# A change to a kernel

A Trainium2 kernel in raw Bass. Each change is traced through the code before it is run; then its result is given, and at the end why.

## The inputs

From the reference program:

~~~python
D_MODEL = 1024
BATCH = 1
SEQ = 256
DEPTH = 1
DEC_BATCH = 8
DEC_SEQ = 8
PAST_LEN = 2048
PAGE_SIZE = 128
HEAD_DIM = 64
N_Q_HEADS = 8
N_KV_HEADS = 2
GROUP = N_Q_HEADS // N_KV_HEADS
ATTN_WIDTH = N_Q_HEADS * HEAD_DIM
KV_WIDTH = N_KV_HEADS * HEAD_DIM
WINDOW = 128
ROPE_THETA = 500000.0
ROPE_DIM = HEAD_DIM // 4
CONV_WIDTH = D_MODEL - ATTN_WIDTH
CONV_K = 31
MIX_WIDTH = ATTN_WIDTH + CONV_WIDTH
IN_WIDTH = ATTN_WIDTH + 2 * KV_WIDTH + 2 * CONV_WIDTH
N_EXPERTS = 32
TOP_K = 4
D_FF = D_MODEL
SWIGLU_LIMIT = 7.0
SWIGLU_ALPHA = 1.702
MOE_BLOCK = 256
RMS_EPS = 1e-5
LN_EPS = 1e-5
kernel_name = "hymba_swa_sink_conformer_conv_moe_step"
_drawn_inputs = setup_inputs
def setup_inputs(seed: int = 0) -> dict:
    key = jax.random.key(seed)
    ks = jax.random.split(key, 24)
    f32 = jnp.float32
    nrm = lambda k, shape, s: jax.random.normal(k, shape, f32) * s
    return {
        "x_prompt": nrm(ks[0], (BATCH, SEQ, D_MODEL), 1.0),
        "x_sample": nrm(ks[1], (DEC_BATCH, DEC_SEQ, D_MODEL), 1.0),
        "cache_k": nrm(ks[2], (DEPTH, DEC_BATCH, WINDOW, N_KV_HEADS, HEAD_DIM), 1.0),
        "cache_v": nrm(ks[3], (DEPTH, DEC_BATCH, WINDOW, N_KV_HEADS, HEAD_DIM), 1.0),
        "state_conv": nrm(ks[4], (DEPTH, DEC_BATCH, CONV_K - 1, CONV_WIDTH), 0.5),
        "attn_norm_g": 1.0 + nrm(ks[5], (DEPTH, D_MODEL), 0.01),
        "w_in": nrm(ks[6], (DEPTH, D_MODEL, IN_WIDTH), D_MODEL ** -0.5),
        "attn_sinks": nrm(ks[7], (DEPTH, N_Q_HEADS), 0.5),
        "conv_w": nrm(ks[8], (DEPTH, CONV_K, CONV_WIDTH), CONV_K ** -0.5),
        "conv_b": nrm(ks[9], (DEPTH, CONV_WIDTH), 0.01),
        "conv_ln_g": 1.0 + nrm(ks[10], (DEPTH, CONV_WIDTH), 0.01),
        "conv_ln_b": nrm(ks[11], (DEPTH, CONV_WIDTH), 0.01),
        "w_out": nrm(ks[12], (DEPTH, MIX_WIDTH, D_MODEL), MIX_WIDTH ** -0.5),
        "ffn_norm_g": 1.0 + nrm(ks[13], (DEPTH, D_MODEL), 0.01),
        "router_w": nrm(ks[14], (DEPTH, D_MODEL, N_EXPERTS), D_MODEL ** -0.5),
        "router_b": nrm(ks[15], (DEPTH, N_EXPERTS), 0.01),
        "w1": nrm(ks[16], (DEPTH, N_EXPERTS, D_MODEL, 2 * D_FF), D_MODEL ** -0.5),
        "b1": nrm(ks[17], (DEPTH, N_EXPERTS, 2 * D_FF), 0.01),
        "w2": nrm(ks[18], (DEPTH, N_EXPERTS, D_FF, D_MODEL), D_FF ** -0.5),
        "b2": nrm(ks[19], (DEPTH, N_EXPERTS, D_MODEL), 0.01),
        "final_norm_g": 1.0 + nrm(ks[20], (D_MODEL,), 0.01),
    }
def setup_inputs(seed=0):
    import zlib
    import numpy as np
    out = dict(_drawn_inputs(seed))
    spreads = {}
    factors = {'attn_sinks': 8.0, 'b1': 8.0, 'b2': 8.0, 'final_norm_g': 5.882}
    for name, (base, spread) in spreads.items():
        noise = np.random.default_rng([zlib.crc32(name.encode()), seed]).standard_normal(out[name].shape)
        drawn = base * np.exp(spread * noise) if base else spread * noise
        out[name] = __import__('jax').numpy.asarray(drawn.astype(out[name].dtype))
    for name, factor in factors.items():
        out[name] = (out[name] * factor).astype(out[name].dtype)
    return out
~~~

## The kernel

This version passes the check below. Parts that the changes do not touch are left out, as marked.

~~~python
from contextlib import ExitStack
import concourse.bass as bass
from concourse import mybir
F32 = mybir.dt.float32
U32 = mybir.dt.uint32
I32 = mybir.dt.int32
ALU = mybir.AluOpType
ACT = mybir.ActivationFunctionType
AX = mybir.AxisListType
P = 128
D = 1024
KD = D // P
NT = 3
TOK = 320
# ... lines 15 to 17 left out
NS = 8
W = 128
HD = 64
G = 4
CW = 512
CJ = CW // P
TAPS = 31
# ... lines 25 to 34 left out
ORDER = (2, 0, 1)
# ... lines 36 to 60 left out
T_SINK, T_PAR, T_N = 124, 148, 176
# ... lines 62 to 64 left out
def tables():
# ... lines 66 to 94 left out
    scale = HD ** -0.5
# ... lines 96 to 114 left out
def hybrid_step(nc, x_prompt, x_sample, cache_k, cache_v, state_conv, small_rows, states, keys, w_ug, w_qkv, w_out,
                router_w, router_b, w1, b1, w2, b2, final_norm_g, consts, aconsts,
                y_prompt, y_sample, nk_p, nv_p, nc_p, nk_old, nk_new, nv_old, nv_new, nc_old, nc_new, h_dram):
    with ExitStack() as ctx:
        def sb(name, shape, dt=F32):
            return ctx.enter_context(nc.sbuf_tensor(name, shape, dt))
        def sem(name):
            return ctx.enter_context(nc.semaphore(name))
        def bc(ap, n):
            return ap.unsqueeze(len(ap.shape)).to_broadcast([*ap.shape, n])
        WA = sb("WA", [P, 16384])
        WB = sb("WB", [P, 16384])
        W2 = sb("W2", [P, 8192])
        w1buf = [WA[:, :].rearrange("p (c n) -> p c n", c=4),
# ... lines 129 to 147 stand in the diff
        q_sb = c3[:, 0:1280].rearrange("p (g t) -> p g t", g=G)
        rq_sb = c3[:, 1280:2560].rearrange("p (g t) -> p g t", g=G)
        krt = c3[:, 2560:2560 + 192].rearrange("p (n i h d) -> p n i h d", n=4, i=NT, h=2)
# ... lines 151 to 155 left out
        XT = W2B[:, 0:3072].rearrange("p (k t) -> p k t", k=KD)
        hTr = W2B[:, 3072:4096].rearrange("p (k t) -> p k t", k=KD)
        X = W2B[:, 4096:7168].rearrange("p (i n) -> p i n", i=NT)
        mixT = XT
# ... lines 160 to 168 left out
        par = small_in[:, T_PAR:T_N]
        cwT = small_in[:, 0:T_SINK].rearrange("p (j t) -> p j t", j=CJ)
# ... lines 171 to 175 left out
        ssq, var, std, rstd = (small[:, 3 * n:3 * n + 3] for n in range(4))
        idle, eps = small[:, 152:153], small[:, 153:154]
        mx, nm, sd, rs, den = (small[:, 16 + 24 * n:40 + 24 * n].rearrange("p (g r) -> p g r", g=6) for n in range(5))
        stats = sb("stats", [P, NT, 6])
        mv = sb("mv", [P, NT, 2])
# ... lines 181 to 217 left out
        fin = WA[:, 0:3072].rearrange("p (i n) -> p i n", i=NT)
        junk = WA[:, 6144:9216].rearrange("p (i n) -> p i n", i=NT)
        gfin = WA[:, 12288:13312]
        gfin2 = WA[:, 13312:13824]
        pair = WA[:, 13824:13952]
        PS = ctx.enter_context(nc.psum_tensor("PS", [P, 8, 512], F32))
        KVP = PS[:, 0:2, :].rearrange("p b n -> p (b n)")[:, 0:768].rearrange("p (i n) -> p i n", i=NT)
        ident_in, consts_in, aconsts_in, small_rows_in, st_in = sem("ident_in"), sem("consts_in"), sem("aconsts_in"), sem("small_rows_in"), sem("st_in")
        x_in = [sem(f"x_in{i}") for i in range(NT)]
        caches_in, late_in = sem("caches_in"), sem("late_in")
# ... lines 228 to 238 stand in the diff
                 "res_ok pick_ok xg_done xg_ok cnt_ok oh_ok ohm_ok rhs_ok route_ok stab_ok tab_done tab_ok gt_tp gt_ok vec act pool").split()
        S = {n: sem(n) for n in names}
        conv_step = [sem(f"conv_step{j}") for j in range(CJ)]
# ... lines 242 to 266 stand in the diff
        def chunk_of(k):
            return 2 * (k % 2) + k // 2 % 2
        PT_ORDER = [(0, 0), (1, 0), (2, 0), (2, 1), (3, 0), (3, 1), (4, 0), (5, 0)]
# ... lines 270 to 277 left out
        def turned_p(eng, copy, n):
            eng.wait_ge(S["pt_done"], n + 2 if n in (2, 4) else n + 1)
# ... lines 280 to 284 left out
        UG = [(6, 7), (2, 3), (4, 5), (3, 4)]
# ... lines 286 to 290 left out
        def _(sp):
# ... lines 292 to 294 left out
            for c in range(4):
                if c == 3:
                    sp.dma_start(c3[:, 2048:2048 + CJ * NB * CTX], states).then_inc(st_in, 16)
                sp.dma_start(WB[:, 2048 * c:2048 * c + 2048], w_ug[:, 2048 * c:2048 * c + 2048]).then_inc(ug_in[c], 16)
            sp.dma_start(C[:, P:C_N], consts[:, P:C_N]).then_inc(consts_in, 16)
            for c in range(2):
                sp.dma_start(WB[:, 8192 + 3072 * c:11264 + 3072 * c], w_qkv[:, 3072 * c:3072 * c + 3072]).then_inc(qkv_in, 16)
# ... lines 302 to 309 left out
            for h in range(2):
                sp.dma_start(wout[64 * h:64 * h + 64, G:KD, :],
                             w_out[0, 256 * h:256 * h + 256, :].rearrange("(g d) n -> d g n", g=G)).then_inc(wout_in, 16)
            sp.dma_start(wout[:, 0:G, :], w_out[0, 512:1024, :].rearrange("(j p) n -> p j n", p=P)).then_inc(wout2_in, 16)
# ... lines 314 to 318 left out
            sp.wait_ge(S["ug_done"], CJ)
# ... lines 320 to 323 left out
            sp.wait_ge(S["an_ok"], 2 * CJ)
            sp.dma_start(nc_p, hTr[:, 0, 0:CJ * CTX]).then_inc(new_out, 16)
            sp.dma_start(nc_new, hTr[:, 1:3, :].rearrange("p k t -> p (k t)")).then_inc(new_out, 16)
            sp.wait_ge(S["conv_ok"], CJ)
            load_w1(sp, 0, 0, range(2))
            sp.wait_ge(S["zt_tp"], NT)
            load_w1(sp, 0, 0, range(2, 3))
# ... lines 331 to 342 stand in the diff
                sp.dma_start(b2q[E * q:E * q + E, :], b2[0, :, 512 * n:512 * n + 512]).then_inc(b2_in, 16)
            sp.dma_start(sel_ids, consts[:, C_SEL:C_SEL + TPAD]).then_inc(sel_in, 16)
            sp.wait_ge(S["cnt_ok"], 3)
            with sp.Fori(0, E // 2 - 1) as i:
                for u in range(2):
                    end = sp.value_load(cnt_i[0:1, bass.ds(2 * i + (E + u + 1), 1)], min_val=1, max_val=MAXB - 2)
# ... lines 349 to 355 stand in the diff
            sp.wait_ge(w1_used[3], end)
            sp.dma_start(gfin, final_norm_g.partition_broadcast(P)).then_inc(tail_in, 16)
            for n in range(2):
# ... lines 359 to 370 left out
        def _(act):
            step = [0]
            def own(ins):
                step[0] += 1
                ins.then_inc(S["act"], 1)
                act.wait_ge(S["act"], step[0])
            act.dma_start(ident, consts[:, 0:P]).then_inc(ident_in, 16)
            act.dma_start(small_in, small_rows).then_inc(small_rows_in, 16)
            act.wait_ge(S["pads"], 2)
            act.activation(idle, eps, ACT.Sqrt)
            for n, i in enumerate(ARRIVE):
                act.wait_ge(x_in[i], 16)
                cols = 1024 if n < 2 else HEADC
                act.activation(c2[:, 384:384 + cols], X[:, i, 0:cols], ACT.Square, accum_out=ssq[:, i:i + 1]).then_inc(S["ssq_ok"], 1)
                if n == 2:
                    act.wait_ge(S["var_ok"], 1)
                act.wait_ge(S["ssq_ok"], n + 1)
                act.activation(std[:, i:i + 1], ssq[:, i:i + 1], ACT.Sqrt, scale=1.0 / D,
                               bias=eps if n < 2 else var[:, i:i + 1]).then_inc(S["std_ok"], 1)
            act.wait_ge(S["rb_tp"], 2)
            act.copy(rstd_row[:, 0::2, :], PS[:, 6, 0:2 * P].rearrange("p (i t) -> p i t", i=2)).then_inc(S["rb_ok"], 1)
            act.wait_ge(S["rb_tp"], 3)
            act.copy(rstd_row[:, 1, :], PS[:, 7, 0:P]).then_inc(S["rb_ok"], 1)
            act.wait_ge(st_in, 16)
            for j in range(CJ):
                act.copy(aW[:, j, PROMPT // NS:STRIPS, 0:CTX], st_all[:, j]).then_inc(S["st_ok"], 1)
            def spread(j):
                row = aP[:, j, :]
# ... lines 399 to 404 stand in the diff
                    act.wait_ge(S["a_ok"], j - 1)
                act.activation(sg[:, j % 2, :], PS[:, UG[j][1], 0:TOK], ACT.Sigmoid).then_inc(S["sg_ok"], 1)
                spread(j)
# ... lines 408 to 441 left out
            act.wait_ge(S["ug_done"], CJ)
            act.wait_ge(S["a_ok"], CJ - 2)
            act.activation(sg[:, 1, :], PS[:, UG[3][1], 0:TOK], ACT.Exp, scale=-1.0).then_inc(S["sg_ok"], 1)
# ... lines 445 to 448 left out
            act.copy(mixT[:, 0:G, 0:W], PS[:, LATE, :].rearrange("p (g t) -> p g t", g=G)).then_inc(S["o_ok"], 1)
# ... lines 450 to 452 left out
            act.copy(mixT[:, 0:G, W:2 * W], PS[:, 1, :].rearrange("p (g t) -> p g t", g=G)).then_inc(S["o_ok"], 1)
            act.wait_ge(S["o_done"], 6)
            for q in range(2):
                t0 = PROMPT + 32 * q
# ... lines 457 to 464 stand in the diff
                    act.activation(mixT[:, G + j, P * i:P * i + tile_rows(i)], PS[:, LB[i], P * j:P * j + tile_rows(i)], ACT.Silu,
                                   scale=par[:, 12 + j:13 + j], bias=par[:, 16 + j:17 + j]).then_inc(S["mixc_ok"], 1)
            for n, i in enumerate(ORDER):
# ... lines 468 to 470 left out
                act.activation(std[:, i:i + 1], var[:, i:i + 1], ACT.Sqrt).then_inc(S["std2_ok"], 1)
            act.wait_ge(S["d_ok"], 1)
            act.activation(ge, ge, ACT.Exp).then_inc(S["ge_ok"], 1)
            i = ORDER[2]
            act.wait_ge(h_out[ORDER[0]], 16)
            act.activation(H[0], X[:, i, :], ACT.Copy, scale=rstd[:, i:i + 1]).then_inc(S["h_ok"], 1)
# ... lines 477 to 484 left out
            for i in range(NT):
                last = act.activation(tok_m[:, :, i, :], ohm[:, :, i, :], ACT.Copy, scale=C[:, C_TK + i:C_TK + i + 1])
# ... lines 487 to 489 left out
            with act.Fori(0, total) as m:
                act.wait_ge(g_ready, m + 1)
                act.activation(sig, gate, ACT.Sigmoid, scale=ALPHA).then_inc(sig_ready, 1)
                for c in range(2):
# ... lines 494 to 500 stand in the diff
            act.activation(junk[:, 2, 0:512], PS[:, LATE, :], ACT.Square, accum_out=ssq[:, 2:3]).then_inc(fssq, 1)
            act.wait_ge(pair_done, 1)
            act.activation(std[:, 2:3], PS[:, GATE, 0:1], ACT.Sqrt, scale=1.0 / D, bias=eps).then_inc(fstd, 1)
            for i in range(2):
# ... lines 505 to 508 left out
                act.activation(std[:, i:i + 1], ssq[:, i:i + 1], ACT.Sqrt, scale=1.0 / D, bias=eps).then_inc(fstd, 1)
        @block.tensor
        def _(pe):
            mm = nc.tensor.matmul
# ... lines 513 to 550 left out
            pe.wait_ge(S["pads"], 2)
            for n, i in enumerate(ARRIVE):
                pe.wait_ge(x_in[i], 16)
                for k in range(KD):
# ... lines 555 to 558 left out
                last.then_inc(S["xt_tp"], 1)
                if n < 2:
                    warm(2)
            for n, i in enumerate(ARRIVE):
                pe.wait_ge(S["rstd_ok"], n + 1)
# ... lines 564 to 578 stand in the diff
            pe.wait_ge(qkv_in, 32)
            pe.wait_ge(S["a_ok"], 1)
            for i in range(2):
                for k in range(KD):
                    mm(KVP[:, i, :], XT[:, k, P * i:P * i + P], w_qkvs[:, k, 512:768], start=(k == 0), stop=(k == KD - 1))
            for k in range(KD):
                for h in range(2):
                    last = mm(KVP[64 * h:64 * h + 64, 2, 0:P], XT[:, k, PROMPT:TOK], w_qkvs[:, k, 512 + P * h:640 + P * h],
                              start=(k == 0), stop=(k == KD - 1))
            last.then_inc(S["kv_done"], 1)
            for g in range(G):
                pe.wait_ge(S["a_ok"], (2 + g) // 2 + 1)
# ... lines 591 to 602 left out
            pe.wait_ge(S["a_ok"], CJ - 1)
            for g in range(G):
                pe.wait_ge(S["rq_ok"], min(g + 2, G))
                mm(PS[:, 3 + g, 0:TOK], C[:, C_ROT:C_ROT + P], rq_sb[:, g, :], start=True, stop=True).then_inc(S["rot_done"], 1)
            pe.wait_ge(S["qT_ok"], G)
            pe.wait_ge(S["kT_ok"], 1)
            pe.wait_ge(caches_in, 16 * 2)
            pe.wait_ge(S["qT_ok"], G)
            for n, (h, R, K, o, bank) in enumerate(GROUPS):
                hp = slice(64 * h, 64 * h + 64)
                if n < 4:
                    blk = n // 2
                    out = PS[:, bank:bank + 2, :].rearrange("p b n -> p (b n)") if blk else PS[:, bank, :]
                    for g in range(G):
                        last = mm(out[:, K * g:K * g + K], qT[hp, g, W * blk:W * blk + W], kT[hp, 0:K], start=True, stop=True)
                else:
                    for q in range(2):
                        for b in range(4):
                            mm(PS[32 * b:32 * b + 32, bank, 192 * q:192 * q + W],
                               qS[hp, 4 * q + b].rearrange("p g t -> p (g t)"),
                               kcT[hp, 4 * q + b, :], start=True, stop=True)
                    for q in range(2):
                        last = mm(PS[:, bank, 192 * q + W:192 * q + 192],
                                  qS[hp, 4 * q:4 * q + 4].rearrange("p b g t -> p (b g t)"),
# ... lines 627 to 632 stand in the diff
            def turn_p(n):
                g, kb = PT_ORDER[n]
                _, R, K, o, _ = GROUPS[g]
                if g in (2, 3):
# ... lines 637 to 661 left out
            def out_projection(i, ks, ns=range(2)):
                for n in ns:
                    for k in ks:
                        last = mm(PS[:, OB[i][n], :], mixT[:, k, P * i:P * i + P], wout[:, (k + G) % KD, 512 * n:512 * n + 512],
                                  start=(k == 0), stop=(k == KD - 1))
                return last
# ... lines 668 to 704 left out
            for n in range(6, 8):
# ... lines 706 to 709 left out
                for q in range(2):
                    mm(PS[hp, LATE, P * q:P * q + P], kv[0:64, 2, P + 64 * h:P + 64 * h + 64],
                       SALL[0:64, o + 256 + P * q:o + 256 + P * q + P], start=True, stop=False, skip_group_check=True)
                    for b in range(4):
                        last = mm(PS[hp, LATE, P * q + 32 * b:P * q + 32 * b + 32], cv_rows[:, 4 * q + b, 64 * h:64 * h + 64],
# ... lines 715 to 718 left out
            pe.wait_ge(S["conv_ok"], CJ - 1)
            turn_conv(range(CJ - 1), ORDER)
            pe.wait_ge(wout_in, 32)
# ... lines 722 to 730 stand in the diff
            pe.wait_ge(b1_in, 16 * 4)
            turn_z(1)
            for j in range(CJ):
                pe.wait_ge(S["mixc_ok"], j + 1)
                last = sample_projection([G + j])
            last.then_inc(S["op_done"], 2)
            turn_z(2)
            conv = range(G, KD)
            pe.wait_ge(S["mixc_ok"], 2 * CJ)
            out_projection(0, conv, [0]).then_inc(S["op_done"], 1)
            pe.wait_ge(S["mixc_ok"], 3 * CJ)
            turn_rows(0)
            out_projection(0, conv, [1]).then_inc(S["op_done"], 1)
            logits(0)
            turn_rows(1)
            out_projection(1, conv, [0]).then_inc(S["op_done"], 1)
            logits(1)
            out_projection(1, conv, [1]).then_inc(S["op_done"], 1)
# ... lines 749 to 801 left out
            def expert(i, u, counted=None):
                nblk, at = counted or counts(2 * i + u)
                with pe.Fori(0, nblk) as b:
# ... lines 805 to 812 left out
                    for c in range(4):
                        pe.wait_ge(w1_in[u][c], 16 * i + 16)
                        for k in range(2):
                            o = SLOTS * (4 * k + 2 * (c % 2) + c // 2)
                            for s in range(2):
                                for n in range(2):
                                    q = 2048 * k + 1024 * s + 512 * n
                                    last = mm(PS[64 * n:64 * n + 64, s, :], xTe[:, o:o + SLOTS],
# ... lines 821 to 825 left out
                    for c in range(2):
                        pe.wait_ge(h_ready, 2 * m + c + 1)
                        for s in range(2):
                            o = 2 * c + s
# ... lines 830 to 843 stand in the diff
                            turn_x()
            expert(0, 0, first)
            turn_gates()
# ... lines 847 to 856 left out
            for i in (2, 0, 1):
                combine([i]).then_inc(acc_done, 1)
                if i == 0:
                    pe.wait_ge(fssq, 1)
                    mm(PS[:, GATE, 0:1], pair, ssq[:, 2:3], start=True, stop=True).then_inc(pair_done, 1)
        @block.vector
        def _(dve):
            v = nc.vector
            step = [0]
            def own(ins):
                step[0] += 1
                ins.then_inc(S["vec"], 1)
                dve.wait_ge(S["vec"], step[0])
            v.memset(X[64:128, 2, :], 0.0).then_inc(S["pads"], 1)
            v.memset(eps, EPS).then_inc(S["pads"], 1)
            v.memset(mv[:, :, :], 1.0)
            v.memset(aP[:, :, 0:CTX], 0.0).then_inc(S["pad_ok"], 1)
            v.memset(XT[:, :, TOK:TPAD], 0.0)
            v.memset(kv[64:128, 2, :], 0.0)
            def inverse(n):
                i = ARRIVE[n]
                dve.wait_ge(S["std_ok"], n + 1)
                v.reciprocal(rstd[:, i:i + 1], std[:, i:i + 1]).then_inc(S["rstd_ok"], 1)
# ... lines 880 to 883 left out
            v.scalar_tensor_tensor(c2[:, 1408 + HEADC:2432], X[:, i, HEADC:1024], 1.0, X[:, i, HEADC:1024], ALU.mult, ALU.mult,
                                   accum_out=small[:, 154:155]).then_inc(S["ssqv_ok"], 1)
            dve.wait_ge(S["ssqv_ok"], 1)
            v.tensor_scalar(var[:, i:i + 1], small[:, 154:155], 1.0 / D, EPS, ALU.mult, ALU.add).then_inc(S["var_ok"], 1)
            inverse(2)
            dve.wait_ge(small_rows_in, 16)
            dve.wait_ge(S["xt_tp"], NT)
            dve.wait_ge(S["rb_ok"], 2)
            for k in range(KD):
                v.scalar_tensor_tensor(XT[:, k, 0:PROMPT].rearrange("p (i t) -> p i t", i=2),
                                       PS[:, k // 4:4:2, P * (k % 4):P * (k % 4) + P], par[:, k:k + 1], rstd_row[:, 0:2, :],
                                       ALU.mult, ALU.mult).then_inc(S["xt_v"], 1)
                v.scalar_tensor_tensor(XT[:, k, PROMPT:TOK], PS[:, 4, 64 * k:64 * k + 64], par[:, k:k + 1], rstd_row[:, 2, 0:64],
                                       ALU.mult, ALU.mult).then_inc(S["xt_v"], 1)
# ... lines 898 to 905 stand in the diff
                up = UG[j][0]
                if j == 3:
                    own(v.tensor_scalar(sg[:, 1, :], sg[:, 1, :], 1e30, 1.0, ALU.min, ALU.add))
                    own(v.reciprocal(sg[:, 1, :], sg[:, 1, :]))
                v.tensor_tensor(aP[:, j, CTX:CTX + PROMPT], PS[:, up, 0:PROMPT], sg[:, j % 2, 0:PROMPT], ALU.mult)
                v.tensor_tensor(aW[:, j, PROMPT // NS:STRIPS, CTX:WIDE], PS[:, up, PROMPT:TOK].rearrange("p (b t) -> p b t", b=NB),
                                sg[:, j % 2, PROMPT:TOK].rearrange("p (b t) -> p b t", b=NB), ALU.mult).then_inc(S["a_ok"], 1)
            def taps(j, t0, t1):
                for t in range(t0, t1):
# ... lines 915 to 924 stand in the diff
                                  (to[:, PROMPT // NS:STRIPS], aW[:, j, PROMPT // NS:STRIPS, t:t + NS]))
                    else:
                        dve.wait_ge(S["wide_ok"], j + 1)
                        pieces = ((to, aW[:, j, :, t:t + NS]),)
                    for dst, src in pieces:
                        if t == 0:
                            last = v.tensor_scalar(dst, src, w, bias, ALU.mult, ALU.add)
                        elif t == 1:
                            last = v.tensor_scalar(dst, src, w, None, ALU.mult)
                        else:
# ... lines 935 to 941 stand in the diff
                v.tensor_tensor(rq_sb[:, g, :], PS[:, 2 + g, 0:TOK], A[:, A_SIN:A_SIN + TOK], ALU.mult)
                v.tensor_tensor(q_sb[:, g, :], PS[:, 2 + g, 0:TOK], A[:, A_COS:A_COS + TOK], ALU.mult).then_inc(S["rq_ok"], 1)
            def turned_q(g):
                dve.wait_ge(S["rot_done"], g + 1)
                v.tensor_tensor(qT[:, g, :], PS[:, 3 + g, 0:PROMPT], q_sb[:, g, 0:PROMPT], ALU.add)
                v.tensor_tensor(qS[:, :, g, :], PS[:, 3 + g, PROMPT:TOK].rearrange("p (b t) -> p b t", b=NB),
                                q_sb[:, g, PROMPT:TOK].rearrange("p (b t) -> p b t", b=NB), ALU.add).then_inc(S["qT_ok"], 1)
            def scores(g):
# ... lines 950 to 952 left out
                if g < 4:
                    src = PS[:, bank:bank + R * K // 512, :].rearrange("p b n -> p (b n)").rearrange("p (r k) -> p r k", r=R)
                    mask = A[:, A_MP + 2 * W - K:A_MP + 2 * W].unsqueeze(1).to_broadcast([P, R, K])
                else:
                    src = PS[:, bank, 0:R * K].rearrange("p (r k) -> p r k", r=R)
                    mask = A[:, A_MS:A_MS + 384].rearrange("p (r k) -> p r k", r=2)
                v.tensor_tensor(s, src, mask, ALU.add).then_inc(S["s_evac"], 1)
# ... lines 960 to 964 left out
            def shares(g):
                h, R, K, o, bank = GROUPS[g]
                dve.wait_ge(S["exp_ok"], g + 1)
                own(v.tensor_tensor(den[:, g, 0:R], rs[:, g, 0:R], sd[:, g, 0:R], ALU.add))
                v.reciprocal(den[:, g, 0:R], den[:, g, 0:R]).then_inc(S["den_ok"], 1)
# ... lines 970 to 973 left out
            gated(0)
            taps(0, 0, 14)
            gated(1)
# ... lines 977 to 989 stand in the diff
            taps(2, 14, 15)
            for g in range(G):
                turned_q(g)
            taps(2, 15, 18)
            scores(0)
            scores(1)
            taps(2, 18, 19)
# ... lines 997 to 1005 left out
            taps(2, 19, 20)
            shares(5)
            taps(2, 20, TAPS)
            gated(3)
            taps(3, 0, TAPS)
            for n, i in enumerate(ORDER):
                t = tile_rows(i)
# ... lines 1013 to 1022 stand in the diff
            def scored(n):
                i = ORDER[n]
                dve.wait_ge(S["lg_done"], n + 1)
                own(v.scalar_tensor_tensor(lg[:, i, :], PS[:, 2, E * i:E * i + E], rstd[:, i:i + 1], rb[:, :], ALU.mult, ALU.add))
            def top(n):
                i = ORDER[n]
                own(v.max(v8[:, i, :], lg[:, i, :]))
                own(v.max_index(i8[:, i, :], v8[:, i, :], lg[:, i, :]))
                own(v.tensor_copy(idf[:, i, :], i8[:, i, 0:TOPK]))
                if i == 2:
                    own(v.tensor_scalar(idf[:, i, :], idf[:, i, :], C[:, C_PAD + i:C_PAD + i + 1], None, ALU.add))
                own(v.tensor_tensor(oh[:, :, i, :], C[:, C_IE:C_IE + E].unsqueeze(1).to_broadcast([P, TOPK, E]),
# ... lines 1035 to 1065 left out
            def scale(n):
# ... lines 1067 to 1069 left out
            def normed(n):
                i = ORDER[n]
                v.tensor_scalar(H[n], X[:, i, :], rstd[:, i:i + 1], None, ALU.mult).then_inc(S["h_ok"], 1)
# ... lines 1073 to 1099 left out
            def gain_x():
                v.tensor_tensor(xTe.rearrange("p (k s) -> p k s", k=KD), PS[:, LIN, :].rearrange("p (k s) -> p k s", k=KD),
                                bc(par[:, 20:28], SLOTS), ALU.mult).then_inc(xT_ready, 1)
# ... lines 1103 to 1155 left out
            def expert(e):
# ... lines 1157 to 1177 left out
                v.tensor_copy(sel, (C[:, C_E32 + 1:C_E32 + 2] if isinstance(e, int) else C[:, bass.ds(e + C_E32 + 1, 1)]).to_broadcast([P, SLOTS])).then_inc(sel_ready, 1)
            dve.wait_ge(h_out[ORDER[2]], 16)
# ... lines 1180 to 1187 left out
            v.scalar_tensor_tensor(fin[:, 2, 0:512], PS[:, LATE, :], rstd[:, 2:3], gfin2, ALU.mult, ALU.mult).then_inc(y_ok, 1)
            for i in range(2):
                dve.wait_ge(fstd, i + 2)
                own(v.reciprocal(rstd[:, i:i + 1], std[:, i:i + 1]))
                v.scalar_tensor_tensor(fin[:, i, :].rearrange("p (h n) -> p h n", h=2), PS[:, OB[i][0]:OB[i][0] + 2, :],
                                       rstd[:, i:i + 1], gfin.rearrange("p (h n) -> p h n", h=2), ALU.mult, ALU.mult).then_inc(y_ok, 1)
        @block.gpsimd
        def _(pool):
            g = nc.gpsimd
            pool.wait_ge(S["ug_done"], 1)
            for src, dst in ((cache_k, nk_old), (cache_v, nv_old)):
                pool.dma_start(dst, src[0, :, NS:W].rearrange("b w h d -> b (w h d)")).then_inc(out_done, 16)
            pool.dma_start(nc_old, state_conv[0, :, NS:CTX, :].rearrange("b t n -> b (t n)")).then_inc(out_done, 16)
# ... lines 1201 to 1211 left out
            for j in range(CJ):
                pool.wait_ge(S["a_ok"], j + 1)
                g.tensor_copy(a_new[:, j, :].rearrange("p (b t) -> p b t", b=NB), aW[:, j, PROMPT // NS:STRIPS, CTX:WIDE]).then_inc(S["an_ok"], 1)
# ... lines 1215 to 1236 left out
            with pool.Fori(0, total) as m:
# ... lines 1238 to 1240 left out
                g.tensor_copy(gcol[:, :], stab[:, bass.ds(m + 2, 1)]).then_inc(turn, 1)
# ... lines 1242 to 1250 left out
def laid_out(inputs):
    import numpy as np
    def columns(a):
        return np.reshape(a, (-1, P)).T
    gains = np.reshape(inputs["ffn_norm_g"], (2, 2, P, 2)).transpose(2, 3, 1, 0).reshape(P, 8)
    taps = np.reshape(inputs["conv_w"], (TAPS, CJ, P)).transpose(2, 1, 0).reshape(P, CJ * TAPS)
    sinks = np.asarray(inputs["attn_sinks"]).reshape(2, G)
# ... lines 1258 to 1260 left out
    for h in range(2):
        sink_rows[:, 4 + h, 0:2] = sinks[h][(np.arange(P) // NS) % G][:, None]
    small_rows = np.concatenate([taps, sink_rows.reshape(P, 24), columns(inputs["attn_norm_g"]), columns(inputs["conv_b"]),
                                 columns(inputs["conv_ln_g"]), columns(inputs["conv_ln_b"]), gains], axis=1)
# ... lines 1265 to 1271 stand in the diff
    import numpy as np
    def window(old, new):
        return np.concatenate([np.reshape(old, (1, NB, W - NS, 2, HD)), np.reshape(new, (1, NB, NS, 2, HD))], axis=2)
    nc_p = np.reshape(out[4], (P, CJ, CTX)).transpose(2, 1, 0).reshape(1, 1, CTX, CW)
    nc_new = np.reshape(out[10], (P, CJ, NB, NS)).transpose(2, 3, 1, 0).reshape(1, NB, NS, CW)
    nc_s = np.concatenate([np.reshape(out[9], (1, NB, CTX - NS, CW)), nc_new], axis=2)
    return (out[0], out[1], np.reshape(out[2], (1, 1, W, 2, HD)), np.reshape(out[3], (1, 1, W, 2, HD)), nc_p,
# ... lines 1279 to 1298 left out
~~~

## The check

Each version is built for the chip and then run in the instruction-level simulator with its race detector on. The run must end, and the outputs must be finite and agree with the reference within bounds. A version can fail by a data race, a semaphore race, a deadlock, NaN or inf, wrong values, a read of memory that it has not written, or a refusal by the build. The simulator fills memory that was never written with NaN and refuses most reads of bytes that still belong to an earlier tile.

## Change 1, to the kernel above

~~~diff
--- before.py
+++ after.py
@@ -129,19 +129,20 @@
                  WB[:, :].rearrange("p (c n) -> p c n", c=4)]
         W2B = sb("W2B", [P, 8192])
         w2buf = [w[:, :].rearrange("p (k n) -> p k n", k=KD) for w in (W2, W2B)]
-        w_ugs = WB[:, 0:KD * 1024].rearrange("p (k n) -> p k n", k=KD)
+        w_ugs = WB[:, 0:KD * 1024].rearrange("p (j k n) -> p j k n", j=CJ, k=KD)
         w_qkvs = WB[:, KD * 1024:KD * 1792].rearrange("p (k n) -> p k n", k=KD)
         cv_rows = WB[:, 15360:16384].rearrange("p (b n) -> p b n", b=NB)
         wout = w2buf[0]
         aP = WA[:, 0:4 * 286].rearrange("p (j t) -> p j t", j=CJ)
         aW = WA[:, 1144:1144 + CJ * STRIPS * WIDE].rearrange("p (j s t) -> p j s t", j=CJ, s=STRIPS)
-        odd = WA[:, 7224:7864].rearrange("p (n t) -> p n t", n=2)
+        odds = [WA[:, 7224 + TOK * n:7224 + TOK * n + TOK].rearrange("p (s t) -> p s t", t=NS) for n in range(2)]
         c2 = WA[:, 8192:12288]
         c3 = WA[:, 12288:16384]
         rstd_row = c2[:, 0:TPAD].rearrange("p (i t) -> p i t", i=NT)
         qT = c2[:, 0:1024].rearrange("p (g t) -> p g t", g=G)
         qS = c2[:, 1024:1280].rearrange("p (b g t) -> p b g t", b=NB, g=G)
         yc = c2[:, 1280:2560].rearrange("p (j t) -> p j t", j=CJ)
+        sums = [yc[:, j, :].rearrange("p (s t) -> p s t", t=NS) for j in range(CJ)]
         kcT = c2[:, 2560:3584].rearrange("p (b n) -> p b n", b=NB)
         kT = c2[:, 3584:3968]
         st_all = c3[:, 2048:2048 + CJ * NB * CTX].rearrange("p (j b t) -> p j b t", j=CJ, b=NB)
@@ -228,11 +229,11 @@
         ug_in = [sem(f"ug_in{c}") for c in range(4)]
         qkv_in, wout_in, wout2_in = (sem(n) for n in ("qkv_in", "wout_in", "wout2_in"))
         w1_in = [[sem(f"w1_in{u}{c}") for c in range(4)] for u in range(2)]
-        w2_in = [[sem(f"w2_in{u}{c}") for c in range(2)] for u in range(2)]
+        w2_in = [[sem(f"w2_in{u}{c}") for c in range(4)] for u in range(2)]
         sel_in, tail_in = sem("sel_in"), sem("tail_in")
         out_done, new_out, y_out = sem("out_done"), sem("new_out"), sem("y_out")
         h_out = [sem(f"h_out{i}") for i in range(NT)]
-        names = ("pads wide_ok rstd_ok st_ok pad_ok ssq_ok ssqv_ok var_ok std_ok xt_tp rb_tp rb_ok xt_v ug_done sg_ok a_ok "
+        names = ("pads first_ok wide_ok rstd_ok st_ok pad_ok ssq_ok ssqv_ok var_ok std_ok xt_tp rb_tp rb_ok xt_v ug_done sg_ok a_ok "
                  "conv_ok kv_done kv_ok q_done rot_done rq_ok qT_ok krot_ok kT_tp kT_ok s_done s_evac nm_ok "
                  "exp_ok den_ok p_ok pa_ok pt_done pt_ok o_done o_ok ln_tp lnv_ok lns_ok z_ok zt_tp mixc_ok "
                  "op_done x2_ok ssq2_ok var2_ok std2_ok h_ok h_tp hT_ok hT_used lg_done lgs_ok d_ok ge_ok m_ok g_ok rk_done an_ok "
@@ -242,25 +243,25 @@
         xg_ready, pool_step, xtp_ready, xT_ready = sem("xg_ready"), sem("pool_step"), sem("xtp_ready"), sem("xT_ready")
         w1_used = [sem(f"w1_used{c}") for c in range(4)]
         g_ready, sig_ready = sem("g_ready"), sem("sig_ready")
-        w2_used = [sem(f"w2_used{c}") for c in range(2)]
+        w2_used = [sem(f"w2_used{c}") for c in range(4)]
         h_ready, htp_ready, hT_ready = sem("h_ready"), sem("htp_ready"), sem("hT_ready")
         sel_ready, y_ready, back_ready, combined = sem("sel_ready"), sem("y_ready"), sem("back_ready"), sem("combined")
         b1_in, vstep, turn, b2_in = (sem(n) for n in ("b1_in", "vstep", "turn", "b2_in"))
         turned, acc_done, pair_done = sem("turned"), sem("acc_done"), sem("pair_done")
         fssq, fstd, y_ok = sem("fssq"), sem("fstd"), sem("y_ok")
         w1_v = w1.rearrange("l e (c p k) n -> p (l e) c (k n)", p=P, k=2)
-        w2_v = w2.rearrange("l e (c p k) n -> p (l e) c (k n)", p=P, k=4)
+        w2_v = w2.rearrange("l e (h p q k) n -> p (l e) h q (k n)", h=2, p=P, q=2)
         h_halves = h_dram.rearrange("t (h n) -> (t h) n", h=2)
         def load_w1(eng, u, e, chunks=range(4)):
             for c in chunks:
                 src = w1_v[:, e, c, :] if isinstance(e, int) else \
                     w1_v[:, bass.ds(e, 1), c, :].rearrange("p o n -> p (o n)")
                 eng.dma_start(w1buf[u][:, c], src).then_inc(w1_in[u][c], 16)
-        def load_w2(eng, u, e, chunks=range(2)):
-            for c in chunks:
-                src = w2_v[:, e, c, :] if isinstance(e, int) else \
-                    w2_v[:, bass.ds(e, 1), c, :].rearrange("p o n -> p (o n)")
-                eng.dma_start(w2buf[u][:, 4 * c:4 * c + 4, :].rearrange("p k n -> p (k n)"), src).then_inc(w2_in[u][c], 16)
+        def load_w2(eng, u, e, quarters=range(4)):
+            for c in quarters:
+                src = w2_v[:, e, c // 2, c % 2, :] if isinstance(e, int) else \
+                    w2_v[:, bass.ds(e, 1), c // 2, c % 2, :].rearrange("p o n -> p (o n)")
+                eng.dma_start(w2buf[u][:, 2 * c:2 * c + 2, :].rearrange("p k n -> p (k n)"), src).then_inc(w2_in[u][c], 16)
         def rows_of(k):
             o = 256 * chunk_of(k) + k // 4
             return slice(o, o + 255, 2)
@@ -331,12 +332,12 @@
             sp.wait_ge(S["op_done"], 2 * NT)
             load_w2(sp, 0, 0)
             sp.wait_ge(S["lg_done"], NT)
-            load_w2(sp, 1, 1, range(1))
+            load_w2(sp, 1, 1, range(2))
             sp.wait_ge(S["xg_done"], 1)
             sp.wait_ge(S["res_ok"], 4)
             sp.wait_ge(S["h_ok"], NT)
             sp.wait_ge(h_out[ORDER[1]], 16)
-            load_w2(sp, 1, 1, range(1, 2))
+            load_w2(sp, 1, 1, range(2, 4))
             sp.wait_ge(S["tab_done"], 1)
             for q in range(4):
                 n = q % 2
@@ -349,7 +350,7 @@
                     for c in range(4):
                         sp.wait_ge(w1_used[c], end)
                         load_w1(sp, u, 2 * i + u + 2, [c])
-                    for c in range(2):
+                    for c in range(4):
                         sp.wait_ge(w2_used[c], end)
                         load_w2(sp, u, 2 * i + u + 2, [c])
             end = sp.value_load(cnt_i[0:1, 2 * E - 1:2 * E], min_val=1, max_val=MAXB - 2)
@@ -399,6 +400,13 @@
                 windows = bass.AP(tensor=row.tensor, offset=row.offset, ap=[list(row.ap[0]), [NS, PROMPT // NS], [1, WIDE]])
                 act.wait_ge(S["a_ok"], j + 1)
                 act.copy(aW[:, j, 0:PROMPT // NS, :], windows).then_inc(S["wide_ok"], 1)
+                if j in (1, 2):
+                    act.wait_ge(S["wide_ok"], j + 1)
+                    act.activation(sums[j], aW[:, j, :, 0:NS], ACT.Identity, scale=cwT[:, j, 0:1], bias=par[:, 8 + j:9 + j])\
+                        .then_inc(S["first_ok"], 1)
+                    if j == 2:
+                        act.wait_ge(S["conv_ok"], 1)
+                    act.activation(odds[j % 2], aW[:, j, :, 1:1 + NS], ACT.Copy, scale=cwT[:, j, 1:2]).then_inc(S["first_ok"], 1)
             for j in range(CJ - 1):
                 act.wait_ge(S["ug_done"], j + 1)
                 if j >= 2:
@@ -457,8 +465,9 @@
                 act.copy(mixT[:, 0:G, t0:t0 + 32].rearrange("p g (b t) -> p b g t", b=4),
                          PS[:, LATE, P * q:P * q + P].rearrange("p (b g t) -> p b g t", b=4, g=G)).then_inc(S["o_ok"], 1)
             act.activation(idle, eps, ACT.Sqrt)
-            act.wait_ge(S["lnv_ok"], NT)
-            act.activation(std, mv[:, :, 1], ACT.Sqrt, bias=eps).then_inc(S["lns_ok"], 1)
+            for n, i in enumerate(ORDER):
+                act.wait_ge(S["lnv_ok"], n + 1)
+                act.activation(std[:, i:i + 1], mv[:, i, 1:2], ACT.Sqrt, bias=eps).then_inc(S["lns_ok"], 1)
             for n, i in enumerate(ORDER):
                 act.wait_ge(S["zt_tp"], n + 1)
                 for j in range(CJ):
@@ -494,7 +503,7 @@
                     act.wait_ge(htp_ready, 2 * m + c + 1)
                     act.copy(hT[:, 2 * c:2 * c + 2], PS[:, c, 0:256].rearrange("p (s h t) -> p s h t", s=2, h=2))\
                         .then_inc(hT_ready, 1)
-                act.wait_ge(w2_used[1], m + 1)
+                act.wait_ge(w2_used[3], m + 1)
                 act.copy(ysb, PS[:, MIX, :]).then_inc(y_ready, 1)
             act.activation(idle, eps, ACT.Sqrt)
             act.wait_ge(acc_done, 1)
@@ -564,15 +573,15 @@
                 mm(PS[:, 6 + n // 2, P * (n % 2):P * (n % 2) + P], rstd[:, i:i + 1].to_broadcast([P, P]), ident, start=True, stop=True)\
                     .then_inc(S["rb_tp"], 1)
             def up_and_gate(j, k):
-                for n, o in enumerate((0, 512)):
-                    last = mm(PS[:, UG[j][n], 0:TOK], w_ugs[:, k, o + P * j:o + P * j + P], XT[:, k, 0:TOK],
+                for n in range(2):
+                    last = mm(PS[:, UG[j][n], 0:TOK], w_ugs[:, j, k, P * n:P * n + P], XT[:, k, 0:TOK],
                               start=(k == 0), stop=(k == KD - 1))
                 return last
             for j in range(CJ - 1):
                 for k in range(KD):
+                    if k == 0:
+                        pe.wait_ge(ug_in[j], 16)
                     if j == 0:
-                        if k % 2 == 0:
-                            pe.wait_ge(ug_in[k // 2], 16)
                         pe.wait_ge(S["xt_v"], 2 * k + 2)
                     last = up_and_gate(j, k)
                 last.then_inc(S["ug_done"], 1)
@@ -627,6 +636,7 @@
                                   kT[hp, PROMPT:TOK], start=True, stop=True)
                 last.then_inc(S["s_done"], 1)
             pe.wait_ge(S["s_evac"], 3)
+            pe.wait_ge(ug_in[CJ - 1], 16)
             for k in range(KD):
                 last = up_and_gate(CJ - 1, k)
             last.then_inc(S["ug_done"], 1)
@@ -722,9 +732,10 @@
             out_projection(0, range(G))
             pe.wait_ge(S["o_ok"], 4)
             sample_projection(range(G))
+            out_projection(1, range(G), [0])
             pe.wait_ge(S["conv_ok"], CJ)
             turn_conv([CJ - 1], ORDER)
-            out_projection(1, range(G))
+            out_projection(1, range(G), [1])
             turn_z(0)
             pe.wait_ge(wout2_in, 16)
             pe.wait_ge(late_in, 32)
@@ -830,14 +841,16 @@
                             last = tp(PS[:, c, P * s:P * s + P], act_h[:, o:o + 509:4], ident)
                         last.then_inc(htp_ready, 1)
                     for h in range(2):
-                        pe.wait_ge(w2_in[u][h], 16 * i + 16)
                         for s in range(4):
+                            if s % 2 == 0:
+                                pe.wait_ge(w2_in[u][2 * h + s // 2], 16 * i + 16)
                             if h == 0 and s % 2 == 0:
                                 pe.wait_ge(hT_ready, 2 * m + s // 2 + 1)
                             for n in range(2):
                                 last = mm(PS[64 * n:64 * n + 64, MIX, :], hT[:, s, h, :], w2buf[u][:, 4 * h + s, 512 * n:512 * n + 512],
                                           start=(s == 0 and h == 0), stop=(s == 3 and h == 1))
-                        last.then_inc(w2_used[h], 1)
+                            if s % 2 == 1:
+                                last.then_inc(w2_used[2 * h + s // 2], 1)
                         if h == 0:
                             pe.wait_ge(xg_ready, 16 * m + 16)
                             pe.sem_inc(turned, 1)
@@ -898,8 +911,6 @@
             dve.wait_ge(S["pad_ok"], 1)
             dve.wait_ge(S["st_ok"], CJ)
             ys = yc[:, :, PROMPT:TOK].rearrange("p j (b t) -> p j b t", b=NB)
-            sums = [yc.rearrange("p j (s t) -> p j s t", t=NS)[:, j] for j in range(CJ)]
-            odds = [odd.rearrange("p n (s t) -> p n s t", t=NS)[:, n] for n in range(2)]
             narrow = (2, 0, 0, 8)
             def gated(j):
                 dve.wait_ge(S["sg_ok"], j + 1)
@@ -915,10 +926,13 @@
                     to = odds[j % 2] if t % 2 else sums[j]
                     w = cwT[:, j, t:t + 1]
                     bias = par[:, 8 + j:9 + j]
-                    if t == 1 and j > 1:
+                    if t == 1 and j == 3:
                         dve.wait_ge(S["conv_ok"], j - 1)
-                    if t > 1:
-                        dve.wait_ge(conv_step[j], t - 1)
+                    begun = 2 if j in (1, 2) else 0
+                    if begun and t == 2:
+                        dve.wait_ge(S["first_ok"], 2 * j)
+                    elif t > 1 + begun:
+                        dve.wait_ge(conv_step[j], t - 1 - begun)
                     if t < narrow[j]:
                         dve.wait_ge(S["a_ok"], j + 1)
                         pieces = ((to[:, 0:PROMPT // NS], aP[:, j, t:t + PROMPT].rearrange("p (s t) -> p s t", t=NS)),
@@ -935,7 +949,7 @@
                             last = v.scalar_tensor_tensor(dst, src, w, dst, ALU.mult, ALU.add)
                     last.then_inc(conv_step[j], 1)
                 if t1 == TAPS:
-                    dve.wait_ge(conv_step[j], TAPS)
+                    dve.wait_ge(conv_step[j], TAPS - (2 if j in (1, 2) else 0))
                     v.tensor_tensor(sums[j], sums[j], odds[j % 2], ALU.add).then_inc(S["conv_ok"], 1)
             def rotated(g):
                 dve.wait_ge(S["q_done"], g + 1)
@@ -977,13 +991,13 @@
             taps(0, 14, 28)
             gated(2)
             taps(0, 28, TAPS)
-            taps(1, 0, 24)
+            taps(1, 2, 26)
             dve.wait_ge(consts_in, 16)
             dve.wait_ge(aconsts_in, 16)
             rotated(0)
-            taps(1, 24, TAPS)
+            taps(1, 26, TAPS)
             rotated(1)
-            taps(2, 0, 7)
+            taps(2, 2, 7)
             rotated(2)
             taps(2, 7, 14)
             rotated(3)
@@ -1013,10 +1027,10 @@
                 dve.wait_ge(S["ln_tp"], n + 1)
                 own(v.bn_stats(stats[0:t, i, :], PS[0:t, LB[i], :]))
                 v.bn_aggr(mv[0:t, i, :], stats[0:t, i, :]).then_inc(S["lnv_ok"], 1)
-            dve.wait_ge(S["lns_ok"], 1)
-            own(v.reciprocal(rstd, std))
             for n, i in enumerate(ORDER):
                 t = tile_rows(i)
+                dve.wait_ge(S["lns_ok"], n + 1)
+                own(v.reciprocal(rstd[:, i:i + 1], std[:, i:i + 1]))
                 v.tensor_scalar(zr[0:t, i, :], PS[0:t, LB[i], :], mv[0:t, i, 0:1], rstd[0:t, i:i + 1], ALU.subtract, ALU.mult)\
                     .then_inc(S["z_ok"], 1)
             dve.wait_ge(new_out, 16 * OUTS)
@@ -1265,7 +1279,7 @@
     states = np.reshape(inputs["state_conv"], (NB, CTX, CJ, P)).transpose(3, 2, 0, 1).reshape(P, CJ * NB * CTX)
     keys = np.reshape(inputs["cache_k"], (NB, W, P)).transpose(2, 0, 1).reshape(P, NB * W)
     w_in = np.reshape(inputs["w_in"], (KD, P, 1792)).transpose(1, 0, 2)
-    w_ug = w_in[:, :, 768:1792].reshape(P, KD * 1024)
+    w_ug = w_in[:, :, 768:1792].reshape(P, KD, 2, CJ, P).transpose(0, 3, 1, 2, 4).reshape(P, KD * 1024)
     w_qkv = w_in[:, :, 0:768].reshape(P, KD * 768)
     return [("small_rows", small_rows), ("states", states), ("keys", keys), ("w_ug", w_ug), ("w_qkv", w_qkv)]
 def assembled(out):
~~~

### Trace

1. Hunks in order.
 - `w_ugs` is viewed as (j k n). `odds` and `sums` move to the shared scope, and `odd` goes.
 - `w2_in` and `w2_used` grow from 2 to 4 entries, `first_ok` is new, and `w2_v` and `load_w2` go by quarters.
 - SP loads W2B as `range(2)` then `range(2, 4)`, and its loop covers 4 quarters.
 - ACT computes taps 0 and 1 for j = 1 and 2.
 - The LayerNorm `std` is computed per tile on ACT, and ACT waits `w2_used[3]`.
 - PE reads the new `w_ugs`, waits `ug_in[j]` per j and `ug_in[3]` later.
 - PE runs `out_projection(1, range(G), [0])` before `conv_ok` CJ.
 - PE waits and increments per w2 quarter.
 - DVE skips taps 0 and 1 for j = 1 and 2, with shifted counts.
 - The DVE reciprocal goes per tile, and the host permutes `w_ug`.

2. Does the host order match the view? The host reshapes columns to (KD, 2, CJ, P) and transposes to (P, CJ, KD, 2, P). The offset is 2048j + 256k + 128·half + n. The kernel view has n = 256 and slices `P * n:P * n + P`. For j=2, k=5, gate: 4096+1280+128, the same on both sides. DMA chunk c holds j = c exactly. PE waits `ug_in[0..2]` at k == 0 and `ug_in[CJ - 1]` before the last group. Each wait covers the chunk it reads.

3. Does w2 keep its rows? The old row is 512c+4p+k in slot 4c+k. The new row is 512h+4p+2q+k, in slots 2(2h+q)+k = 4h+2q+k, which is identical. (k n) is contiguous. Quarters 0 and 1 fill W2B 0:4096 and 2 and 3 fill 4096:8192, so the SP waits protecting `XT`, `hTr` and `X` still stand before the same bytes.

4. Expert loop counts. For h=0, s=0 PE waits quarter 0, and for s=2 quarter 1; for h=1, quarters 2 and 3. Each `w2_used` entry gains one per block, at s=1 or s=3. SP waits each at `end` before overwriting that quarter. The final matmul of the block (h=1, s=3) increments `w2_used[3]`, so ACT's `m + 1` wait covers the stopped MIX sum.

5. ACT taps: who wrote the operands? `aW` prompt strips are written by `act.copy`, then `act.wait_ge(S["wide_ok"], j + 1)` follows. Sample columns CTX:WIDE come from `gated(j)`, covered by `a_ok` j+1. State columns come from ACT's `st_ok` copies; DVE waited `st_ok` CJ before any `a_ok`, and ACT waits that `a_ok`. `cwT` and `par` are covered in the same way through DVE's `small_rows_in` wait. `sums[1]` is c2 1600:1920 and `sums[2]` 1920:2240; DVE's earlier scratch there completed before `ssqv_ok`, which DVE waited. Identity with pointer scale and bias, and Copy with a pointer scale, fit the affine form that the Trainium skill's ScalarE page gives an ACTIVATE.

6. Does `odds[0]` for j=2 collide with j=0? ACT waits `conv_ok` 1, which is incremented by j=0's last add. DVE reaches that add after `gated(2)`, needing only `sg_ok` 3 and `wide_ok` 1, both given earlier by ACT, so there is no cycle. `odds[1]` for j=1 has no earlier user, and for j=3 DVE still waits `conv_ok` 2.

7. Shifted counts. For j=1, t=2 waits `first_ok` 2; t=3 follows behind that wait and touches `odds`; t=4 waits `conv_step` 1, tap 2; t=30 waits 27, tap 28. Taps 2 to 30 give 29, matching `TAPS - 2`. For j=2 the wait is `first_ok` 4. The slices 2–26, 26–31 and 2–7 onward leave no gap.

8. LayerNorm. ACT waits `lnv_ok` n+1 for ORDER[n] and writes one `std` column. DVE waits `lns_ok` n+1 and completes the reciprocal through `own` before use. Rows 64 up of tile 2 hold mv = 1.0 from the memset. The waits match in order and column.

9. The moved projection. Is OB[1][0] free when PE writes it before `conv_ok` CJ? `mixT` columns 128:256 are ready by `o_ok` 4. The definitions of `OB`, `LB` and `LATE` are left out, so the bank has to be inferred from uses.
 - DVE finishes `taps(2, 20, TAPS)`, giving `conv_ok` 3, and only then runs `gated(3)`, whose two multiplies read `PS[:, up, ...]` with up = UG[3][0] = 3.
 - PE passes `pe.wait_ge(S["conv_ok"], CJ - 1)` at 3, so that wait does not cover `gated(3)`. It then writes the three LB banks, OB[0]'s two, and the sample projection's bank.
 - These six appear to be distinct, with OB[1]'s two making eight: the projections hold open sums while `turn_z` reuses LB. For the earlier code to be safe on printed waits alone, bank 3 would have to be one of OB[1]'s, unless an unseen line before `out_projection(0)` holds a wait that covers OB[0]'s.
 - `fin` reads `OB[i][0]:OB[i][0] + 2`, so OB[1] would in the first case be (2,3) or (3,4). Logits are in `PS[:, 2, E * i:...]`, and `logits(0)` is issued while OB[1][0]'s result is fresh, so bank 2 does not fit. In that case it would be (3,4), with [0] being bank 3.

10. Does any other wait put `gated(3)` before the moved matmuls? `o_ok` comes from ACT, which waited `a_ok` CJ−2 before its Exp and `o_done` from PE; nothing printed there comes after `gated(3)`. `wout_in` DMAs are issued by SP before its `an_ok` wait. The old place followed `conv_ok` 4, issued after `taps(3)`, hence after `gated(3)`. The new place loses that edge. One unseen line before `out_projection(0)` and the body of `turn_conv` could hold an `a_ok` wait; none is printed. The Trainium skill's PSUM page says a TensorE write against a VectorE read of one bank and quadrant is a collision, not an arbitration.

11. Weighing. The weight, w2, tap and LayerNorm edits close on their waits and numbers. The half projection moved ahead of `conv_ok` CJ is the open place: if that inference holds, it writes bank 3 with nothing printed ordering it after DVE's read of that bank. The bank rests on inference, so the forecast of a data race is moderate.

Verdict before the run: it fails with a data race (chance of passing: 46 in 100).

### Result

The version passed the check.

## Why change 1 passed

A near version failed with a semaphore race:

~~~text
SemaphoreRace: DVE (I-1895) waits for semaphore $220 conv_step2 >= 2, which can be met by Activation (I-325) (incremented it to 2) and also by DVE (I-1893) (incremented it to 3): on hardware the wait may pass after either.
~~~

From that version to this one:

~~~diff
--- before.py
+++ after.py
@@ -234,5 +234,5 @@
         out_done, new_out, y_out = sem("out_done"), sem("new_out"), sem("y_out")
         h_out = [sem(f"h_out{i}") for i in range(NT)]
-        names = ("pads wide_ok rstd_ok st_ok pad_ok ssq_ok ssqv_ok var_ok std_ok xt_tp rb_tp rb_ok xt_v ug_done sg_ok a_ok "
+        names = ("pads first_ok wide_ok rstd_ok st_ok pad_ok ssq_ok ssqv_ok var_ok std_ok xt_tp rb_tp rb_ok xt_v ug_done sg_ok a_ok "
                  "conv_ok kv_done kv_ok q_done rot_done rq_ok qT_ok krot_ok kT_tp kT_ok s_done s_evac nm_ok "
                  "exp_ok den_ok p_ok pa_ok pt_done pt_ok o_done o_ok ln_tp lnv_ok lns_ok z_ok zt_tp mixc_ok "
@@ -404,8 +404,8 @@
                     act.wait_ge(S["wide_ok"], j + 1)
                     act.activation(sums[j], aW[:, j, :, 0:NS], ACT.Identity, scale=cwT[:, j, 0:1], bias=par[:, 8 + j:9 + j])\
-                        .then_inc(conv_step[j], 1)
+                        .then_inc(S["first_ok"], 1)
                     if j == 2:
                         act.wait_ge(S["conv_ok"], 1)
-                    act.activation(odds[j % 2], aW[:, j, :, 1:1 + NS], ACT.Copy, scale=cwT[:, j, 1:2]).then_inc(conv_step[j], 1)
+                    act.activation(odds[j % 2], aW[:, j, :, 1:1 + NS], ACT.Copy, scale=cwT[:, j, 1:2]).then_inc(S["first_ok"], 1)
             for j in range(CJ - 1):
                 act.wait_ge(S["ug_done"], j + 1)
@@ -929,6 +929,9 @@
                     if t == 1 and j == 3:
                         dve.wait_ge(S["conv_ok"], j - 1)
-                    if t > 1:
-                        dve.wait_ge(conv_step[j], t - 1)
+                    begun = 2 if j in (1, 2) else 0
+                    if begun and t == 2:
+                        dve.wait_ge(S["first_ok"], 2 * j)
+                    elif t > 1 + begun:
+                        dve.wait_ge(conv_step[j], t - 1 - begun)
                     if t < narrow[j]:
                         dve.wait_ge(S["a_ok"], j + 1)
@@ -947,5 +950,5 @@
                     last.then_inc(conv_step[j], 1)
                 if t1 == TAPS:
-                    dve.wait_ge(conv_step[j], TAPS)
+                    dve.wait_ge(conv_step[j], TAPS - (2 if j in (1, 2) else 0))
                     v.tensor_tensor(sums[j], sums[j], odds[j % 2], ALU.add).then_inc(S["conv_ok"], 1)
             def rotated(g):
~~~

The place most easily broken is the hand-over of taps 0 and 1 for j = 1 and 2 from ACT to DVE. In the near version both engines incremented `conv_step[j]`. The message shows it: for `conv_step2 >= 2`, ACT's increment reached 2 and DVE's reached 3, so the wait could be met by either engine's work and did not prove which tap had finished.

The rule behind the message is that an increment which a wait does not count must be ordered after that wait or after the increments that it counts. Here ACT's two go to `S["first_ok"]`, and `conv_step[j]` is incremented by DVE alone. `first_ok` has one incrementing engine, ACT, giving 1, 2 for j = 1 and 3, 4 for j = 2; DVE waits `2 * j`, that is 2 and 4, before tap 2. Tap 3 follows that wait on the same queue, with both first taps done. From tap 4 on, `t - 1 - begun` asks for tap t − 2: t = 4 needs 1, t = 30 needs 27. The end needs `TAPS - 2` = 29, the number of DVE taps.

`act.wait_ge(S["conv_ok"], 1)` keeps ACT off `odds[0]` until j = 0 has summed it.

On a chip. No chip run of this version is shown, and a pass in the simulator leaves that open.

The trace in hindsight. Step 10 missed an edge. Step 9 inferred from `fin` and the logits bank that OB[1] is (3,4), so that `out_projection(1, range(G), [0])` writes bank 3, and step 10 took the absence of a printed wait as a likely race with `gated(3)`. The pass shows that the checker found no such conflict, and the printed waits point to the missed edge. With `narrow` 8 for j = 3, `taps(3, 0, TAPS)` waits `wide_ok` 4. The only printed increment of `wide_ok` is in ACT's `spread`, after `act.wait_ge(S["a_ok"], j + 1)`, so `spread(3)` comes after `gated(3)`. Its call is left out, but on ACT it must stand after the Exp that `gated(3)` needs and before the `lnv_ok` waits, and the only left-out lines there precede the second `o_ok` copy. By that inference PE's `pe.wait_ge(S["o_ok"], 4)`, just before `sample_projection(range(G))`, already puts `gated(3)` before the moved matmuls, even if they write bank 3.

Step 9's argument against bank 2 was loosely worded, but its conclusion holds: `out_projection(1, range(G), [0])` opens the OB[1][0] sum before `logits(0)`, and `out_projection(1, conv, [0])` closes it only after, so the sum is still open when the logits go to bank 2.

Step 7 counted the taps correctly, but never asked which engines increment each semaphore. `.then_inc(S["first_ok"], 1)` against `last.then_inc(conv_step[j], 1)` shows that separation. Step 5's claim that DVE waited `small_rows_in` before any `a_ok` holds.

To carry over. When part of an accumulation chain moves to another engine, check that each increment which a wait does not count is ordered after that wait or after the increments that it counts, as one incrementing engine per counting semaphore gives here, and that the receiver's thresholds are shifted by the steps moved. Before an edge is called missing, every wait that stands behind the semaphore in hand should be followed through the other engines.
